# A change to a kernel

A Trainium2 kernel in Tile. Each change is traced through the code before it is run; then its result is given, and at the end why.

## The inputs

From the reference program:

~~~python
D_MODEL = 1024
BATCH = 1
SEQ = 256
DEPTH = 2
N_META = 16
N_MIXERS = 2
POOL_WINDOWS = (2, 4, 8, 16)
N_POOL_GROUPS = len(POOL_WINDOWS)
POOL_GROUP = D_MODEL // N_POOL_GROUPS
DIFF_HEAD_DIM = 64
DIFF_HEADS = D_MODEL // (2 * DIFF_HEAD_DIM)
D_FF = 256 * ((8 * D_MODEL // 3 + 255) // 256)
Q_BLOCK = 128
EPS = 1e-6
N_POOL_LAYERS = (DEPTH + 1) // 2
N_ATTN_LAYERS = DEPTH // 2
kernel_name = 'hybrid_pool_diffattn_macaron'
_drawn_inputs = setup_inputs
def setup_inputs(seed: int = 0) -> dict:
    key = jax.random.key(seed)
    ks = jax.random.split(key, 20)
    f32 = jnp.float32
    nrm = lambda k, s, sc: jax.random.normal(k, s, f32) * sc
    gain = lambda k, s: 1.0 + 0.02 * jax.random.normal(k, s, f32)
    NP, NA = N_POOL_LAYERS, N_ATTN_LAYERS
    return {
        'x': jax.random.normal(ks[0], (BATCH, SEQ, D_MODEL), f32),
        'meta_tokens': nrm(ks[1], (N_META, D_MODEL), 1.0),
        'ffn_norm_pre': gain(ks[2], (DEPTH, 2, D_MODEL)),
        'ffn_norm_post': gain(ks[3], (DEPTH, 2, D_MODEL)),
        'ffn_w1': nrm(ks[4], (DEPTH, 2, D_MODEL, D_FF), D_MODEL ** -0.5),
        'ffn_w3': nrm(ks[5], (DEPTH, 2, D_MODEL, D_FF), D_MODEL ** -0.5),
        'ffn_w2': nrm(ks[6], (DEPTH, 2, D_FF, D_MODEL), D_FF ** -0.5),
        'mix_norm_pre': gain(ks[7], (DEPTH, D_MODEL)),
        'mix_norm_post': gain(ks[8], (DEPTH, D_MODEL)),
        'pool_w': nrm(ks[9], (NP, N_POOL_GROUPS, POOL_GROUP, POOL_GROUP), POOL_GROUP ** -0.5),
        'pool_b': nrm(ks[10], (NP, N_POOL_GROUPS, POOL_GROUP), 0.01),
        'pool_scale': 1.0 + 0.1 * jax.random.normal(ks[11], (NP, D_MODEL), f32),
        'attn_w_qkv': nrm(ks[12], (NA, D_MODEL, 3 * D_MODEL), D_MODEL ** -0.5),
        'attn_w_o': nrm(ks[13], (NA, D_MODEL, D_MODEL), D_MODEL ** -0.5),
        'attn_lambda_q1': nrm(ks[14], (NA, DIFF_HEAD_DIM), 0.1),
        'attn_lambda_k1': nrm(ks[15], (NA, DIFF_HEAD_DIM), 0.1),
        'attn_lambda_q2': nrm(ks[16], (NA, DIFF_HEAD_DIM), 0.1),
        'attn_lambda_k2': nrm(ks[17], (NA, DIFF_HEAD_DIM), 0.1),
        'attn_subln': gain(ks[18], (NA, 2 * DIFF_HEAD_DIM)),
    }
def setup_inputs(seed=0):
    import zlib
    import numpy as np
    out = dict(_drawn_inputs(seed))
    spreads = {}
    factors = {'ffn_norm_post': 3.119,
     'attn_lambda_q1': 200.0,
     'attn_subln': 200.0,
     'mix_norm_pre': 3.01,
     'mix_norm_post': 3.499}
    for name, (base, spread) in spreads.items():
        noise = np.random.default_rng([zlib.crc32(name.encode()), seed]).standard_normal(out[name].shape)
        drawn = base * np.exp(spread * noise) if base else spread * noise
        out[name] = __import__('jax').numpy.asarray(drawn.astype(out[name].dtype))
    for name, factor in factors.items():
        out[name] = (out[name] * factor).astype(out[name].dtype)
    return out
~~~

## The kernel

This version passes the check below. Parts that the changes do not touch are left out, as marked.

~~~python
import math
from contextlib import ExitStack
import concourse.bass as bass
import concourse.tile as tile
from concourse import mybir
from concourse._compat import with_exitstack
from concourse.masks import make_identity
F32 = mybir.dt.float32
F32R = mybir.dt.float32r
AF = mybir.ActivationFunctionType
ALU = mybir.AluOpType
ENG = mybir.EngineType
PSUM = bass.MemoryType.PSUM
P = 128
D = 1024
NK = D // P
NMETA = 16
SEQ = 256
L = NMETA + SEQ
FF = 2816
NB = FF // P
H = 8
HD = 64
EPS = 1e-6
WINDOWS = (2, 4, 8, 16)
NEG = -3.0e38
LAMBDA_INIT = 0.8 - 0.6 * math.exp(-0.3)
UNIT = 1024
W2_CUT = (8, 7, 7)
RAW_BUFS = 6
WT_BUFS = 8
SLACK = 1
BETWEEN = 1
LAST_REFILL = (1, 0)
OUT_FIRST = 2
OUT_REFILL = (1, 1, 1, 1, 1, 0, 0)
FIRST_CUTS = [384, 768]
CUT_UNITS = 3
UPLACE = 1
YORDER = (2, 0, 1, 3)
RMS_REFILL = (1, 1, 1)
SUM_REFILL = 0
LATE = 2
POOL_H = ((0, 1), (1, 2), (2, 4), (4, 6), (6, 8))
POOL_SQ = ((0, 2), (2, 4), (4, 6), (6, 8))
AHEAD = (0, 3, 4, 4, 1)
O1 = (0, 1, 2, 3, 4, 5, 6, 7)
O3 = (3, 4, 0, 5, 1, 6, 2, 7)
OA = (4, 5, 0, 6, 1, 7, 2, 3)
O4 = (1, 0, 2, 3, 4, 5, 6, 7)
ORDER = (O1, O3, OA, OA, O4)
WARM0 = 12
WARM2 = 3
EARLY = (0, 3, 4)
BESIDE = (1, 2, 5)
REFILL = (0, 0, 0, 0, 0, 0, 0, 2)
C_FPRE, C_FPOST, C_MPRE, C_MPOST, C_PB, C_PS, C_SUB, C_META = 0, 32, 64, 80, 96, 104, 112, 113
C_ALL = 114
class Weights:
    def __init__(self, nc, raw_pool, pool, units):
        self.nc, self.raw_pool, self.pool, self.units = nc, raw_pool, pool, units
        self.raws, self.parts = {}, {}
        self.loaded = self.highs = self.done = self.used = self.made = self.taken = 0
    def _load(self):
        u = self.loaded
        src = self.units[u][0]
        self.raws[u] = self.raw_pool.tile([P, UNIT], F32, tag="raw", name="raw")
        for at in self._pieces(u):
            self.nc.sync.dma_start(out=self.raws[u][:, at], in_=src[:, at])
        self.loaded += 1
    def _pieces(self, u):
        cuts = [0] + FIRST_CUTS * (u < CUT_UNITS) + [self.units[u][1]]
        return [slice(a, b) for a, b in zip(cuts, cuts[1:])]
    def load_ahead(self, upto=10 ** 9):
        while self.loaded < min(len(self.units), self.done + RAW_BUFS, upto):
            self._load()
    def _high(self):
        u = self.highs
        if u == len(self.units):
            return
        self.load_ahead()
        n = self.units[u][1]
        self.highs += 1
        hi = self.pool.tile([P, UNIT], F32R, tag="whi", name="whi", bufs=WT_BUFS + 1)
        for at in self._pieces(u):
            self.nc.scalar.copy(out=hi[:, at], in_=self.raws[u][:, at])
        self.parts[u] = [hi, None]
    def split(self, count=1):
        while count and self.done < len(self.units):
            u = self.done
            while self.highs <= min(u + 1, len(self.units) - 1):
                self._high()
            raw = self.raws.pop(u)
            self.done += 1
            lo = self.pool.tile([P, UNIT], F32R, tag="wlo", name="wlo")
            hi = self.parts[u][0]
            for at in self._pieces(u):
                self.nc.vector.tensor_tensor(lo[:, at], raw[:, at], hi[:, at].bitcast(F32), ALU.subtract)
            self.parts[u][1] = lo
            self.made += 1
            count -= 1
            self.load_ahead()
    def take(self):
        u = self.used
        while self.done <= u:
            self.split()
        self.used += 1
        self.taken += 1
        return self.parts.pop(u)
    def refill(self, limit=1, held=SLACK):
        self.split(max(0, min(limit, self.taken - held + WT_BUFS - self.made)))
class Banks:
    def __init__(self, pools):
        self.pools, self.at = pools, 0
    def __call__(self):
        self.at += 1
        return self.pools[(self.at - 1) % len(self.pools)].tile([P, 512], F32, tag="bank", name="bank")
@with_exitstack
def trunk(ctx, tc, ht, w13a, w13b, w2t, w2n, wqkva, wqkv, wo, wp, vec, lamv, mask, band, gpost, out):
    nc = tc.nc
    ctx.enter_context(tc.manual_schedule(engines={ENG.PE, ENG.Activation, ENG.DVE, ENG.SP}))
    const = ctx.enter_context(tc.tile_pool(name="const", bufs=1))
    act = ctx.enter_context(tc.tile_pool(name="act", bufs=1))
    raw_pool = ctx.enter_context(tc.tile_pool(name="raw", bufs=RAW_BUFS))
    wt = ctx.enter_context(tc.tile_pool(name="wt", bufs=WT_BUFS))
    tmp = ctx.enter_context(tc.tile_pool(name="tmp", bufs=2))
    units = []
    early = ExitStack()
    bands = early.enter_context(tc.tile_pool(name="bands", bufs=1, side="right")).tile([P, 4, 176], F32, name="bands")
    wps = []
    def up_units(i, b):
        return [(w13b[i, b - 3, c], 1024) for c in range(2)]
    def ffn_units(i):
        units.extend((w13a[i, k], 1024) for k in range(6))
        for b in range(3, NB):
            units.extend(up_units(i, b))
        for j in range(NK):
            at = 0
            for m in W2_CUT:
                units.append((w2t[i, j, :, at * P:(at + m) * P], m * P))
                at += m
    ffn_units(0)
# ... lines 143 to 153 left out
    hall = act.tile([P, NK, L], F32, name="h")
    h = [hall[:, j, :] for j in range(NK)]
    btall = act.tile([P, NK, L], F32, name="bt")
    vt = const.tile([P, C_ALL], F32, name="vt")
# ... lines 158 to 161 left out
    ones = const.tile([P, P], F32, name="ones")
    nc.gpsimd.memset(ones, -0.5 / D)
    ones_r = const.tile([P, P], F32R, name="ones_r")
    nc.scalar.copy(out=ones_r, in_=ones)
    ones_e = const.tile([P, P], F32, name="ones_e")
    nc.gpsimd.memset(ones_e, -0.5 / P)
    eps_c = const.tile([P, 1], F32, name="eps_c")
    nc.gpsimd.memset(eps_c, EPS)
    zero_c = const.tile([P, 1], F32, name="zero_c")
    nc.gpsimd.memset(zero_c, 0.0)
    ident = const.tile([P, P], F32, name="ident")
    make_identity(nc, ident)
    dummy = const.tile([P, 1], F32, name="dummy")
    nc.scalar.activation(out=dummy, in_=eps_c, func=AF.Abs_reciprocal_sqrt)
    half = const.tile([P, 32], F32, name="half")
    pbs = const.tile([P, NK], F32, name="pbs")
    psg = const.tile([P, NK], F32, name="psg")
    subg = const.tile([P, 1], F32, name="subg")
    pfirst = const.tile([P, 2 * NK], F32, name="pfirst")
    pbg = const.tile([P, NK], F32, name="pbg")
    def mm3(out_ap, a, b, start, stop):
        nc.tensor.matmul(out_ap, lhsT=a[0], rhs=b[0], start=start, stop=False)
        nc.tensor.matmul(out_ap, lhsT=a[1], rhs=b[0], start=False, stop=False)
        nc.tensor.matmul(out_ap, lhsT=a[0], rhs=b[1], start=False, stop=stop)
    def wcol(parts, c, n=P):
        return parts[0][:, c:c + n], parts[1][:, c:c + n]
    def xcol(x, lo, hi):
        return x[0][:, lo:hi], x[1][:, lo:hi]
    def warm(bank, operand, count, n=256):
        idle = bank()
        for _ in range(count):
            nc.tensor.matmul(idle[:, :n], lhsT=operand[:, 0:P], rhs=operand[:, 0:n], start=True, stop=True)
    def newton(out, y, s, n, off):
        t = tmp.tile([P, L], F32, tag="nt", name="nt", bufs=1)[:, :n]
        nc.vector.tensor_tensor(t, y, y, ALU.mult)
        nc.vector.scalar_tensor_tensor(t, s, off, t, ALU.add, ALU.mult)
        nc.vector.scalar_tensor_tensor(out, t, 1.5, y, ALU.add, ALU.mult)
    def rsqrt_table(s, n, eps, tag, width=L):
        y = tmp.tile([P, width], F32, tag=f"ny{tag}", name="ny", bufs=1)[:, :n]
        nc.scalar.activation(out=y, in_=s, func=AF.Abs_reciprocal_sqrt, scale=-2.0, bias=eps_c if eps else zero_c)
        return y
    def rsqrt(s, n, eps, tag, width=L, ahead=None):
        y = rsqrt_table(s, n, eps, tag, width)
        if ahead is not None:
            table(ahead, y[:, 0:1])
        newton(y, y, s, n, -0.5 * EPS if eps else 0.0)
        return y
    def table(func, src):
        nc.scalar.activation(out=dummy, in_=src, func=func)
    class Residual:
        def __init__(self, post, gcol):
            self.post, self.g = post, gcol
            self.t = self.sq = None
            self.n = post.n if post else L
            self.acc = None
            self.x = [None] * NK
            self.hi = [None] * NK
        def begin(self):
            n = self.n
            for j, (a, b) in enumerate(self.post.ab):
                t = tmp.tile([P, L], F32, tag="rt", name="rt")
                nc.vector.tensor_tensor(t[:, :n], b[:, :n], self.post.y, ALU.mult)
                self.hi[j] = act.tile([P, L], F32R, tag=f"xhi{j}", name="xhi")
                nc.vector.tensor_tensor(self.hi[j][:, :n], a[:, :n], t[:, :n], ALU.add)
            if not self.post.near:
                self.refine()
        def refine(self):
            n, post = self.n, self.post
            post.begin_refine()
            t = tmp.tile([P, L], F32, tag="rt", name="rt")
            nc.vector.tensor_tensor(t[:, :n], post.bt[self.lead][:, :n], post.y, ALU.mult)
            post.slope()
            nc.vector.scalar_tensor_tensor(t[:, :n], post.c, 1.5, t[:, :n], ALU.add, ALU.mult)
            self.t = t
        def product(self, j):
            n = self.n
            t = tmp.tile([P, L], F32, tag="rt", name="rt")
            nc.vector.tensor_tensor(t[:, :n], self.post.bt[j][:, :n], self.post.r[:, :n], ALU.mult)
            self.t = t
        def tile(self, j, after=None):
            if self.t is None:
                self.product(j)
            n, g = self.n, vt[:, self.g + j:self.g + j + 1]
            hj = h[j][:, :n]
            nc.vector.tensor_tensor(hj, hj, self.t[:, :n], ALU.add)
            if self.post.r is None:
                self.post.finish()
            hi = self.hi[j]
            if hi is None:
                hi = act.tile([P, L], F32R, tag=f"xhi{j}", name="xhi")
                nc.scalar.mul(out=hi[:, :n], in_=hj, mul=g)
            sq = tmp.tile([P, L], F32, tag="rsq", name="rsq", bufs=3)
            nc.scalar.activation(out=sq[:, :n], in_=hj, func=AF.Square)
            self.t = None
            if after is not None:
                self.product(after)
            self.flush()
            self.sq = sq
            lo = act.tile([P, L], F32R, tag=f"xlo{j}", name="xlo")
            nc.vector.scalar_tensor_tensor(lo[:, :n], hj, g, hi[:, :n].bitcast(F32), ALU.mult, ALU.subtract)
            if after is None:
                self.flush()
            self.x[j] = (hi, lo)
        def flush(self):
            n, sq, self.sq = self.n, self.sq, None
            if self.acc is None or sq is None:
                self.acc = sq
                return
            acc = tmp.tile([P, L], F32, tag="acc", name="acc")
            nc.vector.tensor_tensor(acc[:, :n], self.acc[:, :n], sq[:, :n], ALU.add)
            self.acc = acc
    class Start(Residual):
        def begin(self):
            pass
        def tile(self, j, after=None):
            hi = act.tile([P, L], F32R, tag=f"xhi{j}", name="xhi")
            lo = act.tile([P, L], F32R, tag=f"xlo{j}", name="xlo")
            g = vt[:, self.g + j:self.g + j + 1]
            nc.scalar.mul(out=hi, in_=h[j], mul=g)
            nc.vector.scalar_tensor_tensor(lo, h[j], g, hi.bitcast(F32), ALU.mult, ALU.subtract)
            sq = tmp.tile([P, L], F32, tag="rsq", name="rsq", bufs=3)
            nc.scalar.activation(out=sq, in_=h[j], func=AF.Square)
            self.sq = sq
            self.x[j] = (hi, lo)
            self.flush()
    class Post:
        def __init__(self, n, gains, next_gain, ahead):
            self.n, self.gains, self.next, self.ahead, self.acc = n, gains, next_gain, ahead, None
            self.r = None
            self.near = False
            self.ab = []
            self.bt = [None] * NK
            self.sq = [None] * NK
        def first(self, j):
            if j >= self.ahead:
                return
            self.old(j)
            n = self.n
            b = act.tile([P, L], F32, tag=f"xhi{j}", name="b")
            nc.scalar.mul(out=b[:, :n], in_=self.bt[j][:, :n], mul=vt[:, self.next + j:self.next + j + 1])
            self.ab[j][1] = b
        def old(self, j):
            n = self.n
            a = act.tile([P, L], F32, tag=f"xlo{j}", name="a")
            nc.scalar.mul(out=a[:, :n], in_=h[j][:, :n], mul=vt[:, self.next + j:self.next + j + 1])
            self.ab.append([a, None])
        def new(self, j, y, gain, bias):
            b = act.tile([P, L], F32, tag=f"xhi{j}", name="b")
            nc.scalar.activation(out=b[:, :self.n], in_=y, func=AF.Identity, scale=gain, bias=bias)
            self.ab[j][1] = b
        def scaled(self, j, y, bias=None, vector=False):
            self.bt[j] = btall[:, j, :]
            o, g = self.bt[j][:, :self.n], self.gains[:, j:j + 1]
            if bias is None:
                nc.scalar.mul(out=o, in_=y, mul=g)
            elif vector:
                nc.vector.tensor_scalar(o, y, g, bias, ALU.mult, ALU.add)
            else:
                nc.scalar.activation(out=o, in_=y, func=AF.Identity, scale=g, bias=bias)
        def squared(self, j, y, scale=1.0, bias=0.0, add=True):
            n = self.n
            sq = tmp.tile([P, L], F32, tag="sq", name="sq", bufs=3)
            nc.scalar.activation(out=sq[:, :n], in_=y, func=AF.Square, scale=scale, bias=bias)
            self.sq[j] = sq
            if add and j < NK - 1:
                self.add(j)
        def add(self, j):
            n, sq = self.n, self.sq[j]
            if self.acc is None:
                self.acc = sq
            else:
                acc = tmp.tile([P, L], F32, tag="pacc", name="pacc")
                nc.vector.tensor_tensor(acc[:, :n], self.acc[:, :n], sq[:, :n], ALU.add)
                self.acc = acc
        def rms(self, bank, eps, refill=0):
            n = self.n
            s = bank()
            nc.tensor.matmul(s[:, :n], lhsT=ones, rhs=self.acc[:, :n], start=True, stop=False)
            nc.tensor.matmul(s[:, :n], lhsT=ones, rhs=self.sq[NK - 1][:, :n], start=False, stop=True)
            self.s, self.off = s[:, :n], -0.5 * EPS if eps else 0.0
            w.refill(refill, held=0)
            self.y = rsqrt_table(self.s, n, eps, "r1")
        def rms_near(self, bank, y):
            n = self.n
            self.near = True
            sq = tmp.tile([P, L], F32R, tag="sqr", name="sqr", bufs=1)
            nc.scalar.activation(out=sq[:, :n], in_=y, func=AF.Square)
            s = bank()
            nc.tensor.matmul(s[:, :n], lhsT=ones, rhs=self.acc[:, :n], start=True, stop=False)
            nc.tensor.matmul(s[:, :n], lhsT=ones_r, rhs=sq[:, :n], start=False, stop=True)
            self.s, self.off = s[:, :n], 0.0
            self.y = rsqrt_table(self.s, n, False, "r1")
            w.refill(1, held=0)
        def exact(self):
            n = self.n
            self.add(NK - 1)
            nc.tensor.matmul(self.s, lhsT=ones, rhs=self.acc[:, :n], start=True, stop=True)
            self.y = rsqrt_table(self.s, n, False, "r1e")
        def begin_refine(self):
            self.c = tmp.tile([P, L], F32, tag="nt", name="nt", bufs=1)[:, :self.n]
            nc.scalar.activation(out=self.c, in_=self.y, func=AF.Square)
        def slope(self):
            nc.vector.scalar_tensor_tensor(self.c, self.s, self.off, self.c, ALU.add, ALU.mult)
        def finish(self):
            self.r = tmp.tile([P, L], F32, tag="r1", name="r1", bufs=1)
            nc.vector.scalar_tensor_tensor(self.r[:, :self.n], self.c, 1.5, self.y, ALU.add, ALU.mult)
    def first_blocks(res, us, spans, sums, refill, order):
        taken = []
        def go(k, pairs, start=False, stop=False):
            while len(taken) <= (6 * k + 5) // 8:
                taken.append(w.take())
            for a, x in pairs:
                for q, n in enumerate(spans):
                    u, c = divmod(6 * k + q, 8)
                    nc.tensor.matmul(us[q][:, :n], lhsT=taken[u][a][:, c * P:(c + 1) * P], rhs=x[:, :n],
                                     start=start, stop=stop)
                start = False
        res.lead = order[0]
        res.begin()
        ahead = sum(x is not None for x in res.hi)
        for k in range(ahead):
            go(k, [(0, res.hi[k]), (1, res.hi[k])], start=k == 0)
            if k == 0 and res.post.near:
                res.post.exact()
                res.refine()
        for i, k in enumerate(order):
            last = i == NK - 1
            res.tile(k, None if last else order[i + 1])
# ... lines 390 to 397 left out
            go(k, [(0, lo)], stop=last)
            left = 6 if last else 6 * min(order[i + 1:]) // 8
            w.refill(refill[i], held=max(SLACK, len(taken) - left))
    class Gate:
        def __init__(self, n, r2, pool, per_block):
            self.n, self.r2, self.pool, self.per_block = n, r2, pool, per_block
            self.parts = {}
        def scale(self, u1):
            a = tmp.tile([P, L], F32, tag="ua", name="ua", bufs=3)
            nc.vector.tensor_tensor(a[:, :self.n], u1[:, :self.n], self.r2[:, :self.n], ALU.mult)
            return a
        def silu(self, a):
            self.s = a
            nc.scalar.activation(out=a[:, :self.n], in_=a[:, :self.n], func=AF.Silu)
            return a
        def product(self, b, s, u3):
            n, name = self.n, f"{b}" if self.per_block else ""
            bufs = 1 if self.per_block else 5
            nc.vector.tensor_tensor(s[:, :n], u3[:, :n], s[:, :n], ALU.mult)
            hi = self.pool.tile([P, n], F32R, tag="ghi" + name, name="ghi", bufs=bufs)
            lo = self.pool.tile([P, n], F32R, tag="glo" + name, name="glo", bufs=bufs)
            nc.scalar.copy(out=hi, in_=s[:, :n])
            self.parts[b] = (hi, lo)
            self.left = (lo, s, hi)
        def low(self):
            lo, s, hi = self.left
            nc.vector.tensor_tensor(lo, s[:, :self.n], hi.bitcast(F32), ALU.subtract)
        def group(self, us):
            ss = [self.silu(self.scale(us[2 * b])) for b in range(3)]
            left = []
            for b in range(3):
                self.product(b, ss[b], us[2 * b + 1])
                left.append(self.left)
            w.refill(1)
            for self.left in left:
                self.low()
            w.refill(1)
    def ffn(i, res, ps, post):
        n = L
        def bank():
            return ps.tile([P, 512], F32, tag="bank", name="bank")
        with tc.tile_pool(name=f"ffn{i}", bufs=1, reuse_waits="tile") as gp:
            us = [bank() for _ in range(6)]
            s2 = bank()
            first_blocks(res, us, [n] * 6,
                         lambda: nc.tensor.matmul(s2[:, :n], lhsT=ones, rhs=res.acc, start=True, stop=True),
                         REFILL, ORDER[i])
            r2 = rsqrt(s2[:, :n], n, True, "r2", ahead=AF.Silu)
            post.acc = tmp.tile([P, L], F32, tag="pacc", name="pacc")
            nc.vector.tensor_scalar(post.acc, s2[:, :n], -0.5 * EPS, -2.0 * EPS * D / P, ALU.add, ALU.mult)
            gate = Gate(n, r2, gp, True)
            gate.group(us)
            for b in range(3, NB):
                u1, u3 = bank(), bank()
                for c, u in enumerate((u1, u3)):
                    parts = w.take()
                    for k in range(NK):
                        mm3(u[:, :n], wcol(parts, k * P), res.x[k], k == 0, k == NK - 1)
                    if c == 0:
                        s = gate.silu(gate.scale(u1))
                        w.refill(2)
                    else:
                        gate.product(b, s, u3)
                        w.refill(1)
                        gate.low()
            table(AF.Abs_reciprocal_sqrt, gate.s[:, 0:1])
            for j in range(NK):
                y = bank()
                b = 0
                near = i > 0 and j == NK - 1
                left = []
                for q, m in enumerate(W2_CUT):
                    parts = w.take()
                    for o in range(m):
                        if near:
                            a, x = wcol(parts, o * P), gate.parts[b]
                            nc.tensor.matmul(y[:, :n], lhsT=a[0], rhs=x[0], start=b == 0, stop=False)
                            nc.tensor.matmul(y[:, :n], lhsT=a[1], rhs=x[0], start=False, stop=b == NB - 1)
                            left.append((a[0], x[1]))
                        else:
                            mm3(y[:, :n], wcol(parts, o * P), gate.parts[b], b == 0, b == NB - 1)
                        b += 1
                    if j < NK - 1 or q == 0:
                        w.refill(2)
                if near:
                    post.rms_near(bank, y[:, :n])
                    for q, (a, x) in enumerate(left):
                        nc.tensor.matmul(y[:, :n], lhsT=a, rhs=x, start=False, stop=q == len(left) - 1,
                                         skip_group_check=True)
                post.squared(j, y[:, :n])
                if j < NK - 1:
                    post.scaled(j, y[:, :n])
                    post.first(j)
                if i == 0 and j in (2, 3, 4, 5):
                    for q in (2 * j - 4, 2 * j - 3):
                        wps.append(act.tile([P, 256], F32, tag=f"xlo{q}", name="wp"))
                        nc.sync.dma_start(out=wps[q], in_=wp[q // 4][:, (q % 4) * 256:(q % 4 + 1) * 256])
                        nc.gpsimd.tensor_scalar(wps[q], wps[q], vt[:, C_MPRE + q:C_MPRE + q + 1], None, ALU.mult)
                if i == 0 and j == 1:
                    nc.sync.dma_start(out=bands, in_=band)
            if not post.near:
                post.rms(bank, False, RMS_REFILL[i])
            post.scaled(NK - 1, y[:, :n])
    def pool_mix(old, ps, post):
        def bank():
            return ps.tile([P, 512], F32, tag="bank", name="bank")
# ... lines 504 to 506 left out
        idle = bank()
        warm(lambda: idle, ones, WARM0, P)
        def inner(j):
            g = j // 2
            for ti, (t0, t1) in enumerate(tok):
                nc.tensor.matmul(z[g // 2][ti][:, (g % 2) * 256:(g % 2 + 1) * 256],
                                 lhsT=h[j][:, t0:t1], rhs=wps[j], start=j % 2 == 0, stop=j % 2 == 1)
        with tc.tile_pool(name="poolw", bufs=1, reuse_waits="tile") as pw:
            sq = pw.tile([P, NK, L], F32, name="psq")
            zs = [pw.tile([P, D], F32, name=f"zs{ti}", tag=f"zs{ti}") for ti in range(3)]
            ys = []
            old.begin_refine()
            t = tmp.tile([P, L], F32, tag="rt", name="rt")
# ... lines 520 to 524 left out
            for lo, hi in POOL_H[1:]:
                t = pw.tile([P, 3, L], F32, tag="pt", name="pt", bufs=2)[:, :hi - lo]
                nc.vector.tensor_tensor(t, btall[:, lo:hi], old.r.unsqueeze(1).to_broadcast([P, hi - lo, L]), ALU.mult)
                nc.vector.tensor_tensor(hall[:, lo:hi], hall[:, lo:hi], t, ALU.add)
            for lo, hi in POOL_SQ:
                nc.scalar.activation(out=sq[:, lo:hi], in_=hall[:, lo:hi], func=AF.Square)
            for j in range(NK - LATE):
                inner(j)
            acc = pw.tile([P, 2, L], F32, name="pacc2")
            nc.vector.tensor_tensor(acc, sq[:, 0:2], sq[:, 2:4], ALU.add)
            nc.vector.tensor_tensor(acc, acc, sq[:, 4:6], ALU.add)
            nc.vector.tensor_tensor(acc, acc, sq[:, 6:8], ALU.add)
            nc.vector.tensor_tensor(acc[:, 0], acc[:, 0], acc[:, 1], ALU.add)
            for ti, (t0, t1) in enumerate(tok):
                nc.tensor.matmul(sums[:, ti:ti + 1], lhsT=acc[:, 0, t0:t1], rhs=ones[:, 0:1], start=True, stop=True)
            for j in range(NK - LATE, NK):
                inner(j)
# ... lines 542 to 544 left out
            def normed(q):
                at = slice(q * 512, (q + 1) * 512)
                nc.scalar.mul(out=zs[0][:, at], in_=z[q][0], mul=r2[:, 0:1])
                nc.vector.tensor_scalar(zs[1][:, at], z[q][1], r2[:, 1:2], None, ALU.mult)
                if q:
                    nc.vector.tensor_scalar(zs[2][:, at], z[q][2], r2[:, 2:3], None, ALU.mult)
                else:
                    nc.scalar.mul(out=zs[2][:, at], in_=z[q][2], mul=r2[:, 2:3])
            def pooled(j):
                y = bank()
                ys.append(y)
                g = j // 2
                c = slice(j * P, (j + 1) * P)
                nc.tensor.matmul(y[:, P:SEQ], lhsT=zs[1][:, c], rhs=bands[:, g, 0:P], start=True, stop=True)
                nc.tensor.matmul(y[:, 0:P + NMETA], lhsT=zs[0][:, c], rhs=bands[:, g, 0:P + NMETA],
                                 start=False, stop=True, skip_group_check=True)
                ends = y.rearrange("p (a b) -> p a b", b=SEQ)[:, :, 0:NMETA]
                nc.tensor.matmul(ends, lhsT=zs[2][:, c],
                                 rhs=bands[:, g, P + NMETA:].rearrange("p (a b) -> p a b", b=NMETA),
                                 start=False, stop=True, skip_group_check=True)
                post.squared(j, y[:, :L], vt[:, C_PS + j:C_PS + j + 1], pbs[:, j:j + 1], add=False)
                if j:
                    post.add(j - 1)
            def scaled(j, vector=False):
                post.scaled(j, ys[j][:, :L], pbg[:, j:j + 1], vector)
            def first(j):
                post.new(j, ys[j][:, :L], pfirst[:, j:j + 1], pfirst[:, NK + j:NK + j + 1])
            normed(0)
            normed(1)
# ... lines 574 to 589 left out
    def attention(res, ap, mask_t, nlam, lam, bank_of):
        lam_t, lp, ls = lam
        def bank():
            return bank_of[0]()
        o_parts = [None] * H
        st = {}
        def evac_q(hh, q):
            qf = ap.tile([P, SEQ], F32, tag="qf", name="qf", bufs=3)
            nc.vector.tensor_tensor(qf, q[:, :SEQ], st["r2"][:, :SEQ], ALU.mult)
            st[hh] = {"q": qf}
        def evac_k(hh, k):
            kf = ap.tile([P, L], F32, tag="kf", name="kf", bufs=3)
            nc.vector.tensor_tensor(kf[:, NMETA:], k[:, :SEQ], st["r2"][:, :SEQ], ALU.mult)
            nc.vector.tensor_tensor(kf[:, :NMETA], k[:, SEQ:L], st["r2"][:, SEQ:L], ALU.mult)
            st[hh]["k"] = kf
        def evac_v(hh, v):
            vf = ap.tile([P, L], F32, tag="vf", name="vf", bufs=3)
            nc.scalar.copy(out=vf[:, NMETA:], in_=v[:, :SEQ])
            nc.scalar.copy(out=vf[:, :NMETA], in_=v[:, SEQ:L])
            st[hh]["v"] = vf
        def scores(hh):
            qf, kf = st[hh]["q"], st[hh]["k"]
            out_s = []
            for c in range(2):
                rows = slice(c * HD, (c + 1) * HD)
                b = bank()
                nc.tensor.matmul(b[:, 0:144], lhsT=qf[rows, :P], rhs=kf[rows, :144], start=True, stop=True)
                nc.tensor.matmul(b[:, 144:144 + L], lhsT=qf[rows, P:], rhs=kf[rows, :], start=True, stop=True)
                out_s.append(b)
            return out_s
        def vtrans(hh):
            vf = st[hh]["v"]
            b = bank()
            for i, at in enumerate((NMETA, NMETA + P, 0)):
                nc.tensor.transpose(b[:, i * P:(i + 1) * P], vf[:, at:at + P], ident)
            vh = ap.tile([P, 3 * P], F32, tag="vh", name="vh", bufs=3)
            rc = st["rc"]
            for c in range(3):
                nc.scalar.mul(out=vh[:, c * P:(c + 1) * P], in_=b[:, c * P:(c + 1) * P], mul=rc[:, c:c + 1])
            st[hh]["vh"] = vh
        def softmax_max(hh, sb):
            mx = ap.tile([P, 4], F32, tag="mx", name="mx")
            es = []
            for c in range(2):
                for i, (s, m, n) in enumerate(((sb[c][:, 0:144], mask_t[:, 128:L], 144), (sb[c][:, 144:144 + L], mask_t, L))):
                    t = ap.tile([P, n], F32, tag=f"sc{c}{i}", name="sc")
                    nc.vector.tensor_tensor_reduce(out=t, in0=s, in1=m, scale=1.0, scalar=NEG, op0=ALU.add, op1=ALU.max,
                                                   accum_out=mx[:, 2 * c + i:2 * c + i + 1])
                    es.append(t)
            nc.vector.tensor_scalar(mx, mx, -(HD ** -0.5), None, ALU.mult)
            st[hh]["es"] = (es, mx)
        def softmax_exp(hh):
            es, mx = st[hh]["es"]
            sm = ap.tile([P, 4], F32, tag="sm", name="sm")
            for q in range(4):
                nc.scalar.activation(out=es[q], in_=es[q], func=AF.Exp, scale=HD ** -0.5, bias=mx[:, q:q + 1],
                                     accum_out=sm[:, q:q + 1])
            st[hh]["sm"] = sm
        def softmax_mix(hh):
            es, sm = st[hh]["es"][0], st[hh]["sm"]
            nc.vector.reciprocal(sm, sm)
            at = []
            for i in range(2):
                nc.vector.tensor_scalar(es[2 + i], es[2 + i], sm[:, 2 + i:3 + i], nlam, ALU.mult, ALU.mult)
            for i, n in ((0, 144), (1, L)):
                a = ap.tile([P, n], F32, tag=f"a{i}", name="a", bufs=3)
                nc.vector.scalar_tensor_tensor(a, es[i], sm[:, i:i + 1], es[2 + i], ALU.mult, ALU.add)
                at.append(a)
            st[hh]["a"] = at
        def atrans(hh):
# ... lines 660 to 666 left out
            at = ap.tile([P, 3 * P], F32, tag="at", name="at")
            am = ap.tile([P, 2 * P], F32, tag="am", name="am")
# ... lines 669 to 671 left out
        def mix(hh):
            vh = st[hh]["vh"]
            at, am = st[hh]["at"]
            o = bank()
            nc.tensor.matmul(o[:, 0:256], lhsT=vh[:, 0:P], rhs=at[:, 0:256], start=True, stop=False)
            nc.tensor.matmul(o[:, P:256], lhsT=vh[:, P:2 * P], rhs=at[:, 256:384], start=False, stop=False)
            nc.tensor.matmul(o[:, 0:256], lhsT=vh[:, 2 * P:3 * P], rhs=am, start=False, stop=True)
            sq = ap.tile([P, SEQ], F32, tag="osq", name="osq")
            nc.scalar.activation(out=sq, in_=o[:, :SEQ], func=AF.Square)
            st[hh]["o"] = (o, sq)
        def norm(hh):
            n = SEQ
            o, sq = st[hh]["o"]
            s = bank()
            nc.tensor.matmul(s[:, :n], lhsT=ones_e, rhs=sq, start=True, stop=True)
            y = ap.tile([P, SEQ], F32, tag="oy", name="oy")
            nc.scalar.activation(out=y, in_=s[:, :n], func=AF.Ln, scale=-2.0, bias=eps_c)
            nc.scalar.activation(out=y, in_=y, func=AF.Exp, scale=-0.5)
            st[hh]["n"] = (s, y)
        def scale_o(hh):
            n = SEQ
            o = st[hh]["o"][0]
            s, y = st[hh]["n"]
            newton(y, y, s[:, :n], n, -0.5 * EPS)
            of = ap.tile([P, SEQ], F32, tag="of", name="of")
            nc.vector.scalar_tensor_tensor(of, o[:, :SEQ], subg, y, ALU.mult, ALU.mult)
            st[hh]["of"] = of
        def split_o(hh):
            of = st[hh]["of"]
            hi = ap.tile([P, SEQ], F32R, tag=f"ohi{hh}", name="ohi", bufs=1)
            lo = ap.tile([P, SEQ], F32R, tag=f"olo{hh}", name="olo", bufs=1)
            nc.scalar.copy(out=hi, in_=of)
            nc.vector.tensor_tensor(lo, of, hi.bitcast(F32), ALU.subtract)
            o_parts[hh] = (hi, lo)
# ... lines 706 to 709 left out
        def sums():
            nc.tensor.matmul(s2[:, :L], lhsT=ones, rhs=res.acc, start=True, stop=True)
            for ti, m in enumerate((P, P, NMETA)):
                nc.tensor.matmul(s2[:m, 300 + ti:301 + ti], lhsT=res.acc[:, ti * P:ti * P + m], rhs=ones[:, 0:1],
                                 start=True, stop=True)
# ... lines 715 to 724 left out
        for hh in range(2):
# ... lines 726 to 728 left out
        def project(c, between=None):
            n = SEQ if c == 0 else L
            b = bank()
            parts = w.take()
            for k in range(NK):
                mm3(b[:, :n], wcol(parts, k * P), xcol(res.x[k], 0, n), k == 0, k == NK - 1)
                if k == BETWEEN and between:
                    between()
            return b
        evac_q(2, project(0))
        w.refill(1)
        evac_k(2, project(1))
        sb = scores(0)
# ... lines 742 to 748 left out
        softmax_exp(1)
        w.refill(1)
        softmax_mix(0)
        sb = scores(2)
        vtrans(2)
        softmax_max(2, sb)
        w.refill(2)
        softmax_exp(2)
        softmax_mix(1)
        mixed = {3: (0,), 4: (1,), 5: (2, 3), 6: (4,), 7: (5,)}
        ready = ()
        for hh in range(3, H):
# ... lines 761 to 763 left out
            evac_q(hh, q)
            w.refill(1)
            softmax_mix(hh - 1)
            evac_k(hh, project(1))
# ... lines 768 to 772 left out
            if hh < H - 1:
                w.refill(2)
                evac_v(hh, project(2))
                for m in ready:
# ... lines 777 to 782 left out
                softmax_exp(hh)
        w.refill(LAST_REFILL[0])
        v = project(2, lambda: softmax_max(7, scores(7)))
        softmax_exp(7)
        w.refill(LAST_REFILL[1])
        evac_v(7, v)
        mix(5)
# ... lines 790 to 795 left out
        split_o(5)
        return o_parts, (atrans, mix, norm, scale_o, split_o)
    def attn_out(o_parts, steps, ybank, post, bank_of):
        atrans, mix, norm, scale_o, split_o = steps
        n = SEQ
        ys, parts = [], []
        for j in range(4):
            ys.append(ybank())
            parts.append(w.take())
        def heads(j, lo, hi):
            for hh in range(lo, hi):
                mm3(ys[j][:, :n], wcol(parts[j], hh * P), o_parts[hh], hh == 0, hh == H - 1)
        heads(0, 0, 5)
        mix(6)
        heads(1, 0, 2)
        mix(7)
        norm(6)
        heads(1, 2, 5)
        norm(7)
        scale_o(6)
        scale_o(7)
        split_o(6)
        split_o(7)
        heads(2, 0, 5)
        heads(3, 0, 5)
        for lo in (5, 6):
            for j in range(4):
                heads(j, lo, lo + 1)
        w.refill(OUT_FIRST, held=4 + SLACK)
        for j in range(NK):
            if j >= 4:
                ys.append(ybank())
                parts.append(w.take())
                heads(j, 0, 7)
            heads(j, 7, 8)
            post.squared(j, ys[j][:, :n])
            if j < NK - 1:
                post.scaled(j, ys[j][:, :n])
                post.first(j)
                w.refill(OUT_REFILL[j], held=max(0, 3 - j) + SLACK)
            if j == 5:
                table(AF.Abs_reciprocal_sqrt, post.bt[5][:, 0:1])
        post.rms(bank_of[0], True, 1)
        post.scaled(NK - 1, ys[NK - 1][:, :n])
    def last_ffn(res, fp, ubank, ybank):
        n = SEQ
        gp = fp.tile([P, D], F32, name="gp")
        nc.sync.dma_start(out=gp, in_=gpost)
        us = [ubank() for _ in range(3)] + [ybank() for _ in range(3)]
        s2 = ybank()
        def sums():
            nc.tensor.matmul(s2[:, :n], lhsT=ones, rhs=res.acc[:, :n], start=True, stop=True)
            for t in range(2):
                nc.tensor.matmul(s2[:, 300 + t:301 + t], lhsT=res.acc[:, t * P:(t + 1) * P], rhs=ones[:, 0:1],
                                 start=True, stop=True)
        first_blocks(res, us, [n] * 6, sums, REFILL, ORDER[4])
        r2 = rsqrt(s2[:, :n], n, True, "r2", ahead=AF.Silu)
        epsb = fp.tile([P, 2], F32, name="epsb")
        nc.vector.tensor_scalar(epsb, s2[:, 300:302], -0.5 * EPS, -2.0 * EPS, ALU.add, ALU.mult)
        gate = Gate(n, r2, fp, False)
        gate.group(us)
        gs = gate.parts
        hn = [fp.tile([P, D], F32, name=f"hn{t}", tag=f"hn{t}") for t in range(2)]
        def down(b):
            parts = w.take()
            g = gs.pop(b)
            for t in range(2):
                for d in range(2):
                    mm3(ys[t][d], xcol(g, t * P, (t + 1) * P), wcol(parts, d * 512, 512), b == 0, b == NB - 1)
        for b in range(3, NB):
            u1, u3 = ubank(), ubank()
            for c, u in enumerate((u1, u3)):
                parts = w.take()
                for k in range(NK):
                    mm3(u[:, :n], wcol(parts, k * P), xcol(res.x[k], 0, n), k == 0, k == NK - 1)
                if c == 0:
                    s = gate.silu(gate.scale(u1))
                    w.refill(2)
                else:
                    gate.product(b, s, u3)
                    w.refill(1)
                    gate.low()
            if b == 3:
                ys = [[ybank(), ybank()] for _ in range(2)]
            down(b - 3)
            w.refill(1)
            if b in (8, 10, 12, 14):
                t, d = divmod((b - 8) // 2, 2)
# ... lines 884 to 886 left out
                nc.scalar.copy(out=hn[t][:, d * 512:(d + 1) * 512], in_=tr)
        table(AF.Abs_reciprocal_sqrt, gate.s[:, 0:1])
        last = [(w.take(), gs.pop(b)) for b in range(NB - 3, NB)]
        for t in range(2):
            ms = fp.tile([P, 2], F32, tag="ms", name="ms", bufs=2)
            yg = fp.tile([P, D], F32, tag="yg", name="yg", bufs=2)
            junk = fp.tile([P, 512], F32, tag="junk", name="junk", bufs=2)
            o = fp.tile([P, D], F32, tag="o", name="o", bufs=2)
            for d in range(2):
                y = ys[t][d]
                for q, (parts, g) in enumerate(last):
                    mm3(y, xcol(g, t * P, (t + 1) * P), wcol(parts, d * 512, 512), False, q == 2)
                nc.scalar.activation(out=junk, in_=y, func=AF.Square, scale=1.0 / 32.0, accum_out=ms[:, d:d + 1])
                if d == 0:
                    part = fp.tile([P, 1], F32, tag="part", name="part", bufs=2)
                    nc.vector.tensor_tensor(part, ms[:, 0:1], epsb[:, t:t + 1], ALU.add)
                else:
                    v = fp.tile([P, 1], F32, tag="v", name="v", bufs=2)
                    r = fp.tile([P, 1], F32, tag="r", name="r", bufs=2)
                    q = fp.tile([P, 1], F32, tag="q", name="q", bufs=2)
                    nc.scalar.activation(out=r, in_=ms[:, 1:2], func=AF.Abs_reciprocal_sqrt, bias=part)
                    nc.vector.tensor_scalar(v, ms[:, 1:2], part, -0.5, ALU.add, ALU.mult)
                c = slice(d * 512, (d + 1) * 512)
                nc.vector.scalar_tensor_tensor(yg[:, c], y, 0.5, gp[:, c], ALU.mult, ALU.mult)
            nc.vector.scalar_tensor_tensor(q, r, r, v, ALU.mult, ALU.mult)
            nc.vector.scalar_tensor_tensor(r, q, 1.5, r, ALU.add, ALU.mult)
            for q, (c0, c1) in enumerate(((0, 512), (512, 768), (768, 1024))):
                nc.vector.scalar_tensor_tensor(o[:, c0:c1], yg[:, c0:c1], r, hn[t][:, c0:c1], ALU.mult, ALU.add)
                (nc.scalar if t and q == 1 else nc.sync).dma_start(out=out[t, :, c0:c1], in_=o[:, c0:c1])
    nc.vector.tensor_scalar(half, vt[:, C_FPOST:C_FPOST + 32], 0.5, None, ALU.mult)
    mp0, mp1 = C_MPOST, C_MPOST + NK
    with tc.tile_pool(name="ps", bufs=8, space=PSUM) as ps:
        warm(lambda: ps.tile([P, 512], F32, tag="bank", name="bank"), ones, 11, P)
        post = Post(L, half[:, 0:8], C_MPRE, AHEAD[0])
        ffn(0, Start(None, C_FPRE), ps, post)
        nc.vector.tensor_tensor(pbs, vt[:, C_PB:C_PB + NK], vt[:, C_PS:C_PS + NK], ALU.mult)
# ... lines 923 to 926 left out
        nc.vector.tensor_scalar(subg, vt[:, C_SUB:C_SUB + 1], 1.0 - LAMBDA_INIT, None, ALU.mult)
        old, post = post, Post(L, psg, C_FPRE + 8, AHEAD[1])
        pool_mix(old, ps, post)
        early.close()
        res = Residual(post, C_FPRE + 8)
        post = Post(L, half[:, 8:16], C_FPRE + 16, AHEAD[2])
        ffn(1, res, ps, post)
        res = Residual(post, C_FPRE + 16)
        post = Post(L, half[:, 16:24], C_MPRE + 8, AHEAD[3])
        ffn(2, res, ps, post)
        res = Residual(post, C_MPRE + 8)
        post = Post(SEQ, vt[:, mp1:mp1 + NK], C_FPRE + 24, AHEAD[4])
        late = ExitStack()
        ap = late.enter_context(tc.tile_pool(name="attn", bufs=2, reuse_waits="tile"))
        mask_t = ap.tile([P, L], F32, name="mask_t", bufs=1)
        nc.sync.dma_start(out=mask_t, in_=mask)
        lam_t = ap.tile([P, 4, HD], F32, name="lam_t", bufs=1)
        nc.sync.dma_start(out=lam_t, in_=lamv)
        lp = ap.tile([P, 2, HD], F32, name="lp", bufs=1)
        ls = ap.tile([P, 2], F32, name="ls", bufs=1)
        nlam = ap.tile([P, 1], F32, name="nlam", bufs=1)
        bank_of = [lambda: ps.tile([P, 512], F32, tag="bank", name="bank")]
        o_parts, steps = attention(res, ap, mask_t, nlam, (lam_t, lp, ls), bank_of)
    with ExitStack() as stack:
        pools = [stack.enter_context(tc.tile_pool(name=f"bank{i}", bufs=4 if i == UPLACE else 1, space=PSUM,
# ... lines 952 to 954 left out
        bank_of[0] = ubank
        attn_out(o_parts, steps, ybank, post, bank_of)
        late.close()
        with tc.tile_pool(name="ffn3", bufs=1, reuse_waits="tile") as fp:
            last_ffn(Residual(post, C_FPRE + 24), fp, ubank, ybank)
def _layout(x, meta_tokens, ffn_norm_pre, ffn_norm_post, ffn_w1, ffn_w3, ffn_w2, mix_norm_pre, mix_norm_post,
# ... lines 961 to 964 left out
    def cols(a):
        return np.asarray(a).reshape(-1, P).T
    def first(a):
        n = a.shape[0]
        a = a.transpose(0, 2, 1, 3, 4).reshape(n, P, 6, 8 * P)
        return c(a.transpose(0, 2, 1, 3))
# ... lines 971 to 1002 left out
def kernel(**inputs):
# ... lines 1004 to 1010 left out
    for name, a in laid.items():
        arrays[f"in_{name}"] = a
        args.append(nc.dram_tensor(f"in_{name}", a.shape, mybir.dt.from_np(a.dtype), kind="ExternalInput").ap())
    args.append(nc.dram_tensor("out_0", (2, P, D), F32, kind="ExternalOutput").ap())
# ... lines 1015 to 1020 left out
~~~

## The check

Each version is built for the chip and then run in the instruction-level simulator with its race detector on. The run must end, and the outputs must be finite and agree with the reference within bounds. A version can fail by a data race, a semaphore race, a deadlock, NaN or inf, wrong values, a read of memory that it has not written, or a refusal by the build. The simulator fills memory that was never written with NaN and refuses most reads of bytes that still belong to an earlier tile. Tile gives a tile its slot at its first write; tiles of one tag take their slots in the order in which the code first writes them, while other ready work may be reordered; a deadlock over slots is found when the kernel is built.

## Change 1, to the kernel above

~~~diff
--- before.py
+++ after.py
@@ -33,7 +33,8 @@
 BETWEEN = 1
 LAST_REFILL = (1, 0)
 OUT_FIRST = 2
-OUT_REFILL = (1, 1, 1, 1, 1, 0, 0)
+OUT_REFILL = (1, 1, 1, 1, 1)
+OUT_HELD = 5
 FIRST_CUTS = [384, 768]
 CUT_UNITS = 3
 UPLACE = 1
@@ -43,12 +44,11 @@
 LATE = 2
 POOL_H = ((0, 1), (1, 2), (2, 4), (4, 6), (6, 8))
 POOL_SQ = ((0, 2), (2, 4), (4, 6), (6, 8))
-AHEAD = (0, 3, 4, 4, 1)
+AHEAD = (0, 3, 4, 4, 4)
 O1 = (0, 1, 2, 3, 4, 5, 6, 7)
 O3 = (3, 4, 0, 5, 1, 6, 2, 7)
 OA = (4, 5, 0, 6, 1, 7, 2, 3)
-O4 = (1, 0, 2, 3, 4, 5, 6, 7)
-ORDER = (O1, O3, OA, OA, O4)
+ORDER = (O1, O3, OA, OA, OA)
 WARM0 = 12
 WARM2 = 3
 EARLY = (0, 3, 4)
@@ -288,7 +288,7 @@
         def __init__(self, n, gains, next_gain, ahead):
             self.n, self.gains, self.next, self.ahead, self.acc = n, gains, next_gain, ahead, None
             self.r = None
-            self.near = False
+            self.near, self.nears = False, []
             self.ab = []
             self.bt = [None] * NK
             self.sq = [None] * NK
@@ -341,22 +341,25 @@
             self.s, self.off = s[:, :n], -0.5 * EPS if eps else 0.0
             w.refill(refill, held=0)
             self.y = rsqrt_table(self.s, n, eps, "r1")
-        def rms_near(self, bank, y):
+        def near_square(self, j, y):
+            sq = tmp.tile([P, L], F32R, tag="rsq", name="sqr", bufs=3)
+            nc.scalar.activation(out=sq[:, :self.n], in_=y, func=AF.Square)
+            self.nears.append(sq)
+        def rms_near(self, bank, eps=False):
             n = self.n
-            self.near = True
-            sq = tmp.tile([P, L], F32R, tag="sqr", name="sqr", bufs=1)
-            nc.scalar.activation(out=sq[:, :n], in_=y, func=AF.Square)
+            self.near, self.eps = True, eps
             s = bank()
-            nc.tensor.matmul(s[:, :n], lhsT=ones, rhs=self.acc[:, :n], start=True, stop=False)
-            nc.tensor.matmul(s[:, :n], lhsT=ones_r, rhs=sq[:, :n], start=False, stop=True)
-            self.s, self.off = s[:, :n], 0.0
-            self.y = rsqrt_table(self.s, n, False, "r1")
+            nc.tensor.matmul(s[:, :n], lhsT=ones, rhs=self.whole[:, :n], start=True, stop=False)
+            for q, sq in enumerate(self.nears):
+                nc.tensor.matmul(s[:, :n], lhsT=ones_r, rhs=sq[:, :n], start=False, stop=q == len(self.nears) - 1)
+            self.s, self.off = s[:, :n], -0.5 * EPS if eps else 0.0
+            self.y = rsqrt_table(self.s, n, eps, "r1")
             w.refill(1, held=0)
         def exact(self):
             n = self.n
             self.add(NK - 1)
             nc.tensor.matmul(self.s, lhsT=ones, rhs=self.acc[:, :n], start=True, stop=True)
-            self.y = rsqrt_table(self.s, n, False, "r1e")
+            self.y = rsqrt_table(self.s, n, self.eps, "r1e")
         def begin_refine(self):
             self.c = tmp.tile([P, L], F32, tag="nt", name="nt", bufs=1)[:, :self.n]
             nc.scalar.activation(out=self.c, in_=self.y, func=AF.Square)
@@ -480,7 +483,9 @@
                     if j < NK - 1 or q == 0:
                         w.refill(2)
                 if near:
-                    post.rms_near(bank, y[:, :n])
+                    post.near_square(j, y[:, :n])
+                    post.whole = post.acc
+                    post.rms_near(bank)
                     for q, (a, x) in enumerate(left):
                         nc.tensor.matmul(y[:, :n], lhsT=a, rhs=x, start=False, stop=q == len(left) - 1,
                                          skip_group_check=True)
@@ -822,21 +827,42 @@
             for j in range(4):
                 heads(j, lo, lo + 1)
         w.refill(OUT_FIRST, held=4 + SLACK)
+        def whole(j):
+            heads(j, 7, 8)
+            post.squared(j, ys[j][:, :n])
+            post.scaled(j, ys[j][:, :n])
+            post.first(j)
+            w.refill(OUT_REFILL[j], held=max(0, 3 - j) + SLACK)
+        def highs(j):
+            for hh in range(H):
+                a, x = wcol(parts[j], hh * P), o_parts[hh]
+                nc.tensor.matmul(ys[j][:, :n], lhsT=a[0], rhs=x[0], start=hh == 0, stop=False)
+                nc.tensor.matmul(ys[j][:, :n], lhsT=a[1], rhs=x[0], start=False, stop=hh == H - 1)
+            post.near_square(j, ys[j][:, :n])
+        def lows(j):
+            for hh in range(H):
+                nc.tensor.matmul(ys[j][:, :n], lhsT=parts[j][0][:, hh * P:(hh + 1) * P], rhs=o_parts[hh][1],
+                                 start=False, stop=hh == H - 1, skip_group_check=True)
+            post.squared(j, ys[j][:, :n])
+            post.scaled(j, ys[j][:, :n])
         for j in range(NK):
             if j >= 4:
                 ys.append(ybank())
                 parts.append(w.take())
-                heads(j, 0, 7)
-            heads(j, 7, 8)
-            post.squared(j, ys[j][:, :n])
-            if j < NK - 1:
-                post.scaled(j, ys[j][:, :n])
-                post.first(j)
-                w.refill(OUT_REFILL[j], held=max(0, 3 - j) + SLACK)
-            if j == 5:
-                table(AF.Abs_reciprocal_sqrt, post.bt[5][:, 0:1])
-        post.rms(bank_of[0], True, 1)
-        post.scaled(NK - 1, ys[NK - 1][:, :n])
+            if j < OUT_HELD:
+                if j >= 4:
+                    heads(j, 0, 7)
+                whole(j)
+            else:
+                highs(j)
+                if j == OUT_HELD:
+                    w.refill(1, held=0)
+        post.whole = post.acc
+        table(AF.Abs_reciprocal_sqrt, post.bt[OUT_HELD - 1][:, 0:1])
+        lows(OUT_HELD)
+        post.rms_near(bank_of[0], True)
+        for j in range(OUT_HELD + 1, NK):
+            lows(j)
     def last_ffn(res, fp, ubank, ybank):
         n = SEQ
         gp = fp.tile([P, D], F32, name="gp")
~~~

### Trace

1. The diff, hunk by hunk.
   - Constants: `OUT_REFILL` shrinks to five entries and `OUT_HELD = 5` is new.
   - `AHEAD[4]` goes from 1 to 4 and `ORDER[4]` becomes `OA`, so attention's `Post` touches tags `xhi0..3` and `xlo0..3`.
   - `Post.__init__` gains `nears`.
   - `near_square` is new: an F32R tile on tag `rsq` (3 slots), replacing tag `sqr`. `rms_near` now reads `self.whole` and `self.nears`. `exact` uses `self.eps`.
   - `ffn` calls `near_square`, sets `post.whole`, then calls `rms_near`.
   - `attn_out` gets `whole`, `highs` and `lows`: blocks 5 to 7 do their high products first, and the missing products are added to `ys[5..7]` later.

2. New names. `self.whole` is set by `post.whole = post.acc` in both callers before `rms_near`. `self.eps` is set in `rms_near`, and `exact` runs only under `res.post.near`, which the same method sets. `OUT_REFILL[j]` is indexed for j = 0..4 only, five entries. `refine` reads `post.bt[self.lead]`; the lead is now `OA[0]` = 4, and `scaled(4)` ran in `whole(4)`. The table call reads `post.bt[4]`, also written there. Every name has its writer.

3. Do the `ffn` callers keep their sum? At j = 7, `squared(0..6)` have been added to `post.acc`, so `whole` covers seven blocks plus the seed. One entry in `nears` gives `stop=q == 0`, which is true. Same arithmetic as before.

4. Tag `rsq`, 3 slots. Residual's `sq` tiles are consumed by `flush` within `first_blocks`. In `attn_out` three tiles (j = 5, 6, 7) fill the three slots, and the three `ones_r` matmuls in `rms_near` read them. The next `rsq` writer is `res.tile` in `last_ffn`, behind those matmuls. No fourth tile is wanted while three live. F32R and F32 have equal size, and the activation itself writes F32R, as the matmul with `ones_r` needs.

5. Tag `pacc`, 2 slots. `acc` starts as `sq[0]`; adds for j = 1..4 create #1 to #4, so `whole` = #4. `lows(5)` makes #5 in the slot of #3, whose last read produced #4. `rms_near` then reads #4 on PE. `lows(6)` makes #6 in #4's slot: DVE waits for that PE matmul, which sits before `lows(6)` in PE order and needs #4, made in `whole(4)`, and an older bank. `exact` adds `sq[7]` to #6 as #7, in the slot of #5, already read. The total is blocks 0..7, each once, because `squared(7)` does not add. Tag `sq` holds sq5, sq6, sq7 in three slots.

6. PSUM for `ys`. Lines 952 to 954 are left out, so the precise bank names are unseen; the pool line prints 4 slots for `UPLACE` and 1 for the others. With four single banks in rotation, `ys[4..7]` follow `ys[0..3]`. `ys[5]` needs `ys[1]` released, which `whole(1)` does through `squared` and `scaled`; likewise `ys[6]`, `ys[7]` after `whole(2)`, `whole(3)`. Three banks stay open to the lows. The next claims are `us[3..5]` and `s2` in `last_ffn`, on the banks of `ys[4..7]`; all `lows` and their two ACT reads come earlier in PE and ACT order. No second group opens in a bank in use.

7. Is the partial sum kept? `highs` starts with `start=hh == 0` and ends with stop. `near_square` then reads on ACT. `lows` uses `start=False` with `skip_group_check=True`. The Trainium skill's PSUM page says a matmul without `first_mm` adds where the bit is set, that ScalarE accesses do not change bits, and that a synchronised mid-group read is allowed; `last_mm` has no effect. Tile tracks `near_square(j)` before `lows(j)` on the same tile, so the same-bank collision is closed. The product terms: hi·hi and lo·hi in `highs`, hi·`o_parts[hh][1]` in `lows`: exactly the three of `mm3`.

8. The ubank slots: o6, o7, s6, s7 take four, then the rms `s`. Their last DVE reads are in `scale_o(6)` and `scale_o(7)`, before `heads(2, ...)` in code. `us[0..2]` take the remaining three while `s` lives through `exact` and `slope`. Four slots, four live tiles; a fifth ubank tile appears only after `gate.group`.

9. Weight slots: can `w.refill(1, held=0)` after `highs(5)` hang? Let T be `taken` after the four takes. The cap in `refill(OUT_FIRST, held=5)` is T+3; `whole(0..3)` raise it to T+4..T+7; j = 4 gives taken T+1, cap T+8. At j = 5 the made count is at most T+8, and one split makes index T+8. Its `wlo` reuses index T, and `_high` for T+9 reuses `whi` index T (nine slots). Index T is `parts[4]`, fully read in `whole(4)`. So the copy does not wait for `lows(5)`.
   In `rms_near`, index T+9 needs `wlo` and `whi` of T+1 = `parts[5]`, whose last use is `lows(5)`, ahead in PE order. REFILL's final 2 in `last_ffn` makes T+10 and T+11 at most, with `whi` up to T+12, reusing T+2 and T+3, `parts[6]` and `parts[7]`, read by then. Were fewer units made, older slots would be reused. No cycle.

10. ACT and PE order around the lows. ACT: near 5, weight copy, near 6, near 7, table, squared/scaled 5, rsqrt, copy, squared/scaled 6, 7. PE: highs 5, 6, 7, lows 5, rms matmuls, lows 6, 7. Each PE item waits only on ACT items listed before it, and the reverse holds too. The queues advance.

11. `AHEAD[4] = 4`. `first(j)` for j < 4 writes `a` on `xlo{j}` and `b` on `xhi{j}`; the previous holders are attention's `res.x`, last read by the final `project`, before `attn_out`. `begin` reads `b` into `rt` and then writes `hi` to `xhi{j}`; `lo` follows in `tile(j)` after `a` was read. In `go`, hi parts for k = 0..3 come first, then `order`; parts of `first_blocks` are left out, but `ORDER[3]` = `OA` with `AHEAD[3]` = 4 already uses that path with a near `Post`.
    Width differs: n = SEQ, and every touched slice carries `:n`.

12. Values. The approximate `y` only sets where `hi` is rounded; `lo` is `hj * g - hi` with `hj` built from `finish`'s `r`, refined from `exact`. `eps` true gives off = -0.5·EPS and the bias `eps_c`, the same as the removed `post.rms(..., True, 1)`. The omitted hi·lo part is a small relative error in `y` and is compensated by `lo`. A larger `lo` loses more in the dropped lo·w_lo. Nothing visible moves the result by a noticeable amount.

13. Weighing. No certain fault was found. The riskiest new access is `lows(j)` accumulating into banks that ACT has just read, with weights still held; `start=False` after the `highs` group and the slot count T+8 → `parts[4]` close it. What stays open is the unseen part of `first_blocks` and the bank pools. The forecast is a pass.

Verdict before the run: it passes the check (chance of passing: 86 in 100).

### Result

The version passed the check. It also gave the right result on a Trainium2 chip.

## Why change 1 passed

A near version was refused by the build:

~~~text
ValueError: Not enough space for pool "attn" with 55 kb per partition, max_allocated=0 in MemoryType.SB. There was 54.5 kb per partition left
  Pool allocated at kernel.py:964
  line 1040, in kernel: trunk(tc, *args)
~~~

From that version to this one:

~~~diff
--- before.py
+++ after.py
@@ -343,5 +343,5 @@
             self.y = rsqrt_table(self.s, n, eps, "r1")
         def near_square(self, j, y):
-            sq = tmp.tile([P, L], F32R, tag=f"sqr{len(self.nears)}", name="sqr", bufs=1)
+            sq = tmp.tile([P, L], F32R, tag="rsq", name="sqr", bufs=3)
             nc.scalar.activation(out=sq[:, :self.n], in_=y, func=AF.Square)
             self.nears.append(sq)
@@ -856,4 +856,6 @@
             else:
                 highs(j)
+                if j == OUT_HELD:
+                    w.refill(1, held=0)
         post.whole = post.acc
         table(AF.Abs_reciprocal_sqrt, post.bt[OUT_HELD - 1][:, 0:1])
~~~

Two places could break. One is ordering: `lows(j)` adds to a bank ScalarE has read. Tile orders the accesses on one tile, and `start=False` after the `highs` group adds, by the Trainium skill's PSUM page.

The other is SBUF space, as the near run shows. A `[P, L]` tile of four-byte elements is 272 × 4 = 1,088 bytes per partition. Near: `tag=f"sqr{len(self.nears)}"` with `bufs=1` made three tags, `sqr0` to `sqr2`, because `nears` reaches three in `attn_out`: 3,264 bytes. The kernel before the change spent 1,088 on `sqr`. The build then stopped at pool "attn": 55 kb wanted, 54.5 left.

This version writes `tag="rsq"` with `bufs=3`, three slots that Residual already owns, so it spends nothing extra and frees 3,264 bytes (3.19 KiB) against the near version. That is over six times the 0.5 kb shortfall, leaving about 57.7 if the message's 54.5 is exact.

Sharing is sound because Residual's `sq` tiles are read by `flush` before the near squares come, and the `ones_r` matmuls read those before the next Residual (in `last_ffn`, after `attn_out`) writes the tag again. The rule, that tiles of one tag share `bufs` slots, comes from Tile; the limit comes from the message.

The trace in hindsight. The forecast was right. Step 4 decided it: three `rsq` slots, three tiles, all read before the next writer. It treated the tag as a matter of lifetime and never counted bytes, so the space that sank the near version went unexamined. Recounted, the slots in step 9 hold: the `wlo` of index T+8 reuses T = `parts[4]`, and that of T+9 reuses T+1 = `parts[5]`. The `pacc` chain #1 to #7 in step 5 holds too. Steps 6 and 8 rested on the bank pool lines left out, and step 11 on parts of `first_blocks`. The pass settles those doubts in the simulator; the chip run separately gave the right result.

To carry over. When a change keeps several copies of a temporary alive, multiply tile bytes by tags and `bufs`, and see whether a tag already allocated, whose tiles are dead by then, can hold them.
